# A change to a kernel

A Trainium2 kernel in raw Bass. Each change is traced through the code before it is run; then its result is given, and at the end why.

## The inputs

From the reference program:

~~~python
D_MODEL = 1024
BATCH = 1
SEQ = 256
DEPTH = 2
N_META = 16
LEAD = 128
PAD = LEAD - N_META
Q_BLOCK = 128
CHUNK = 64
EPS = 1e-6
NEG_INF = -1e30
MLA_HEADS = 8
MLA_Q_LORA = 256
MLA_KV_LORA = 128
MLA_NOPE = 64
MLA_ROPE = 32
MLA_V = 64
MLA_QK = MLA_NOPE + MLA_ROPE
MLA_VW = MLA_HEADS * MLA_V
ROPE_THETA = 10000.0
GLA_HEADS = 4
GLA_DK = 64
GLA_DV = 128
GLA_KW = GLA_HEADS * GLA_DK
GLA_VW = GLA_HEADS * GLA_DV
GLA_GATE_RANK = 16
GLA_GATE_NORM = 16.0
HGRN_HEADS = 4
HGRN_DK = 128
HGRN_DV = 128
HGRN_KW = HGRN_HEADS * HGRN_DK
HGRN_VW = HGRN_HEADS * HGRN_DV
N_BRANCH = 3
IN_SPLITS = (MLA_Q_LORA, MLA_KV_LORA, MLA_ROPE, GLA_KW, GLA_KW, GLA_VW, GLA_GATE_RANK, GLA_VW, HGRN_KW, HGRN_KW, HGRN_VW, HGRN_VW, N_BRANCH * D_MODEL)
IN_COLS = sum(IN_SPLITS)
D_FF = 2816
N_EXPERTS = 8
TOP_K = 2
D_EXPERT = 3584
MOE_BLOCK = 128
N_DENSE = (DEPTH + 1) // 2
N_MOE = DEPTH // 2
kernel_name = 'hybrid_mla_gla_hgrn2_moe_block'
~~~

The reference program's inputs, by name, type and shape:

~~~text
x: float32 [1, 256, 1024]
meta_tokens: float32 [16, 1024]
attn_norm: float32 [2, 1024]
w_in: float32 [2, 1024, 7088]
mla_cq_norm: float32 [2, 256]
w_mla_uq: float32 [2, 256, 768]
mla_ckv_norm: float32 [2, 128]
w_mla_ukv: float32 [2, 128, 1024]
mla_q_norm: float32 [2, 96]
mla_k_norm: float32 [2, 96]
w_gla_g2: float32 [2, 16, 256]
b_gla_g: float32 [2, 256]
gla_o_norm: float32 [2, 128]
hgrn_lower_bounds: float32 [2, 512]
hgrn_o_norm: float32 [2, 128]
w_mla_o: float32 [2, 512, 1024]
w_gla_o: float32 [2, 512, 1024]
w_hgrn_o: float32 [2, 512, 1024]
w_out: float32 [2, 1024, 1024]
ffn_norm: float32 [2, 1024]
w_ff_gate: float32 [1, 1024, 2816]
w_ff_up: float32 [1, 1024, 2816]
w_ff_down: float32 [1, 2816, 1024]
w_router: float32 [1, 1024, 8]
b_router: float32 [1, 8]
w_exp_gate: float32 [1, 8, 1024, 3584]
w_exp_up: float32 [1, 8, 1024, 3584]
w_exp_down: float32 [1, 8, 3584, 1024]
~~~

## The kernel

This version passes the check below. Parts that the changes do not touch are left out, as marked.

~~~python
from contextlib import ExitStack
import concourse.bass as bass
import numpy as np
from concourse import mybir
F32, F32R, I32 = mybir.dt.float32, mybir.dt.float32r, mybir.dt.int32
ALU = mybir.AluOpType
ACT = mybir.ActivationFunctionType
AX = mybir.AxisListType
P = 128
D = 1024
KD = D // P
META = 16
SEQ = 256
T = META + SEQ
DEPTH = 2
EPS = 1e-6
NEG = -1e30
GUARD = 40.0
HEADS, NOPE, ROPE, VDIM = 8, 64, 32, 64
QK = NOPE + ROPE
CH = 64
NCH = 5
LP = NCH * CH
OFF = CH - META
GLA_DK = 64
FF = 2816
NF = FF // P
NE = 8
DE = 3584
SWAP = np.roll(np.arange(ROPE), ROPE // 2)
COL = dict(dq=0, dkv=256, kr=384, gq=416, gk=672, gv=928, gd=1440, r=1456,
           hq=1968, hf=2480, hi=2992, hg=3504, gate=4016)
BLOCKS = ((0, META), (META, P), (META + P, P))
RAW, HI, LOOK, LOOK_LO = 6, 4, 3, 2
MRAW, MHI, MLOOK = 7, 6, 4
EC = 512
N_BL = DE // EC
GU = 4 * N_BL
N_DN = DE // P // 2
ITEM = GU + N_DN
NEXT_AT, LOCATE_AT, GATHER_AT = 11, 13, 34
OWN = 9
PCOL = {}
def param_columns():
    at = 0
    for name, n in (("attn", 8), ("ffn", 8), ("cq", 2), ("ckv", 1), ("qn", 1), ("kn", 1), ("bg", 2),
                    ("glao", 1), ("hgrno", 1), ("lb", 4)):
        PCOL[name] = at
        at += n
    return at
NPAR = param_columns()
def chunk_cols(c):
    if c == 0:
        return slice(OFF, CH), slice(0, META)
    return slice(c * CH, (c + 1) * CH), slice(META + (c - 1) * CH, META + c * CH)
def live(layer, kind):
    return slice(META if layer == DEPTH - 1 and kind in ("gate", "r", "hg", "wo", "wout") else 0, T)
def layer_jobs(layer):
    def run(kind, *which):
        return [(kind, i) for i in which]
# ... lines 61 to 70 left out
def ff_jobs(layer):
    jobs = []
    for f in range(NF):
        jobs += [("fg", f), ("fu", f)]
    jobs += [("fd", 3 * m + j) for m in range(8) for j in range(3)]
    return [(layer, k, i) for k, i in jobs]
def tile_shape(kind, i):
    if kind == "wo":
        return 4, 256
    if kind == "fd":
        return min(8, NF - 8 * (i % 3)), P
    return KD, P
# ... lines 83 to 109 left out
def mla_steps(layer):
    out = [("ss", 0), ("vm", 0)]
    for h in range(0, HEADS, 2):
        for s in ("qk", "nrm", "sc", "rc", "pt"):
            out += [(s, h), (s, h + 1)]
        out += [("pv", h + 1)]
    return [(layer, s, i) for s, i in out + [("ot", t) for t in range(4)]]
# ... lines 117 to 132 left out
LATE = dict(ss=(0, 1), vm=(1, 0), qk=(0, 1), nrm=(0, 1), sc=(2, 1), rc=(1, 0), pt=(1, 1), pv=(0, 1),
# ... lines 134 to 158 left out
        for engine, late in zip(shares, (0, *LATE.get(s[1], (0, 0)))):
            shares[engine].setdefault(slot + late, []).append(s)
    return jobs, shares
def bass_hybrid_trunk(nc, A, out):
    jobs, shares = build_schedule()
    NG = len(jobs)
# ... lines 165 to 176 left out
    def J(layer, kind, i):
        return of_job[place[(layer, kind, i)]]
    PE_PART = {"ss", "vm", "qk", "nrm", "sc", "pt", "pv", "gz", "vt", "kt", "ds", "a", "o", "n"}
    ACT_PART = {"ss", "vm", "qk", "nrm", "sc", "rc", "pt", "ot", "gz", "pre", "scan", "mul1", "mul2", "vt", "o"}
    DVE_PART = {"ss", "qk", "nrm", "sc", "rc", "pt", "pv", "ot", "gz", "scan", "mul1", "mul2", "mul3", "kt",
# ... lines 182 to 184 left out
    MLA_NAMES = {"ss", "vm", "qk", "nrm", "sc", "rc", "pt", "pv", "ot"}
    for e, (engine, have) in enumerate(zip(shares, (PE_PART, ACT_PART, DVE_PART))):
# ... lines 187 to 191 left out
    def N(where, name, i, engine):
        return number[(where, name, i)][("pe", "act", "dve").index(engine)]
    ORDER = {1: 0, 2: 1, 0: 2}
    def mixed_by(layer, b, m):
        return 16 * layer + 8 * (ORDER[b] - 1) + m + 1
    def heads_of(unit):
        return 4 if unit % 3 == 0 else 2
    with ExitStack() as ctx:
        def sb(name, shape, dt=F32, c=ctx):
            return c.enter_context(nc.sbuf_tensor(name, shape, dt))
        def sem(name):
            return ctx.enter_context(nc.semaphore(name))
        bank = [ctx.enter_context(nc.psum_tensor(f"bank{i}", [P, 512], F32)) for i in range(8)]
# ... lines 205 to 207 left out
        C = sb("C", [P, A["consts"].shape[1]])
# ... lines 209 to 213 left out
        def gate_of(b, m):
            return (O[:, m // 4, m % 4, :], mixed[:, m, :], gt[:, m, :])[b]
# ... lines 216 to 229 left out
        UH = sb("UH", [P, KD, T], F32R, mix)
        UL = sb("UL", [P, KD, T], F32R, mix)
        ez = sb("ez", [P, 2, T], c=mix)
        tok = ExitStack()
        OH = sb("OH", [P, 4, T], F32R, tok)
        OL = sb("OL", [P, 4, T], F32R, tok)
        Q, K, G, B, X, QE, KE = (sb(n, [P, 2, LP], c=tok) for n in ("Q", "K", "G", "B", "X", "QE", "KE"))
# ... lines 237 to 239 left out
        VT = sb("VT", [P, 4, T], c=tok)
        V = sb("V", [P, 2, 512], c=tok)
        V0 = sb("V0", [META, 512], c=tok)
        KLT = sb("KLT", [P, 4, 256], c=tok)
        S = sb("S", [P, 4, 4, P], c=tok)
        AT = sb("AT", [P, 2, T], c=tok)
        AT_RT = sb("AT_RT", [P, 2, T], c=tok)
# ... lines 247 to 249 left out
        O = sb("O", [P, 2, 4, T], c=tok)
# ... lines 251 to 264 left out
        OT = sb("OT", [P, 4, T], c=tok)
        tok.close()
        dense = ExitStack()
        HH = sb("HH", [P, NF, T], F32R, dense)
        HL = sb("HL", [P, NF, T], F32R, dense)
# ... lines 270 to 276 left out
        utok = sb("utok", [P, 2, D])
# ... lines 278 to 280 left out
        ysb = sb("ysb", [P, D])
        xtok = sb("xtok", [P, D])
# ... lines 283 to 289 left out
        MC = sb("MC", [P, P * 3])
# ... lines 291 to 302 left out
        tk = sb("tk", [P, 4])
        next_row, this_row = sb("next_row", [P, 1], I32), sb("this_row", [P, 1], I32)
        next_w, this_w = sb("next_w", [P, 1]), sb("this_w", [P, 1])
        u_rows = nc.dram_tensor("u_rows", (3 * P, D), F32, kind="Internal").ap()
        y_rows = nc.dram_tensor("y_rows", (3 * P, D), F32, kind="Internal").ap()
# ... lines 308 to 327 left out
        moe_const, turned_u, turned_h = sem("moe_const"), sem("turned_u"), sem("turned_h")
        u_whole, u_hi = sem("u_whole"), sem("u_hi")
        utok_made, acc_loaded = sem("utok_made"), sem("acc_loaded")
        logits_ready, router_diff, router_exp = sem("logits_ready"), sem("router_diff"), sem("router_exp")
        logits_moved = sem("logits_moved")
        chosen, ranked, items_ready = sem("chosen"), sem("ranked"), sem("items_ready")
        sel_ready, marks_made, oh_made, located = sem("sel_ready"), sem("marks_made"), sem("oh_made"), sem("located")
        next_made, this_made, rows_landed = sem("next_made"), sem("this_made"), sem("rows_landed")
        u_stored, h_stored, y_added, rows_added = sem("u_stored"), sem("h_stored"), sem("y_added"), sem("rows_added")
        row_step = sem("row_step")
        x_gathered, xh_made, xl_made = sem("x_gathered"), sem("xh_made"), sem("xl_made")
        mhi_made, mlo_made, chunk_done = sem("mhi_made"), sem("mlo_made"), sem("chunk_done")
        first_lo_made = sem("first_lo_made")
        sg_made, h_made, h_turned, hh_made, hl_made = (
            sem("sg_made"), sem("h_made"), sem("h_turned"), sem("hh_made"), sem("hl_made"))
        y_left, y_right, item_step = sem("y_left"), sem("y_right"), sem("item_step")
        out_stored = sem("out_stored")
        class Steps:
            def __init__(self, eng, s):
                self.eng, self.s, self.n = eng, s, 0
            def __call__(self, ins):
                ins.then_inc(self.s, 1)
                self.n += 1
            def wait(self):
                self.eng.wait_ge(self.s, self.n)
        def drained(eng, o):
            eng.wait_ge(bank_free[o % 2], o // 2 + 1)
        def tile_source(layer, kind, i):
            r, c = tile_shape(kind, i)
            return A["w_dense"][place[(layer, kind, i)], :, 0:r * c].rearrange("p (r c) -> p r c", r=r), (r, c)
        def expert_chunk(e, k):
            return A["w_exp"][bass.ds(e, 1), k, :, :].rearrange("o p c -> (o p) c")
        last_out = of_job[-1]["out"]
        norm_before = {g for g, (_, k, i) in enumerate(jobs) if g and i == 0 and k in ("dq", "fg")}
# ... lines 362 to 375 left out
        def _(sp):
            sp.dma_start(vtok[0:META, 0:2, :], A["meta_tokens"].rearrange("t (k c) -> t k c", k=2)).then_inc(meta_landed, 16)
            sp.dma_start(C[:, 0:2 * P], A["consts"][:, 0:2 * P]).then_inc(meta_landed, 16)
            for half in range(2):
                f = slice(half * (D // 2), (half + 1) * (D // 2))
                sp.dma_start(x_in[:, :, f], A["x"][0, :, f].rearrange("(b p) d -> p b d", p=P)).then_inc(x_landed[half], 16)
            sp.dma_start(par[:], A["params"]).then_inc(par_landed, 16)
            for g, (layer, kind, i) in enumerate(jobs):
                if g == 2:
                    sp.dma_start(C[:, 2 * P:], A["consts"][:, 2 * P:]).then_inc(const_landed, 16)
                if kind == "gk" and i == 0:
                    if layer:
                        drained(sp, J(layer, "dq", 0)["out"] - 1)
                        drained(sp, J(layer, "dq", 0)["out"] - 2)
                    sp.dma_start(wuq[:], A["w_uq"][layer]).then_inc(small_landed, 16)
                    sp.dma_start(wukv[:], A["w_ukv"][layer]).then_inc(small_landed, 16)
                    sp.dma_start(wg2[:], A["w_gla_g2"][layer]).then_inc(small_landed, 16)
                if g >= RAW:
                    sp.wait_ge(stream_done, of_job[g - RAW]["part"] + of_job[g - RAW]["parts"])
                src, (r, c) = tile_source(layer, kind, i)
                sp.dma_start(raw[g % RAW][:, 0:r * c].rearrange("p (r c) -> p r c", r=r), src).then_inc(landed[g % RAW], 16)
            last_wo = J(DEPTH - 1, "wo", 3)
            sp.wait_ge(stream_done, last_wo["part"] + last_wo["parts"])
            sp.wait_ge(mix_done, 16 * DEPTH)
            sp.dma_start(MC[:], A["moe_consts"]).then_inc(moe_const, 16)
            sp.dma_start(wr[:], A["w_router"][0].rearrange("(k p) e -> p k e", p=P)).then_inc(moe_const, 16)
            sp.dma_start(brb[:], A["b_router"][0:1, :].broadcast_to([P, NE])).then_inc(moe_const, 16)
            def load_chunk(e, k):
                sp.dma_start(mraw[k % MRAW][:], expert_chunk(e, k)).then_inc(mlanded[k % MRAW], 16)
            for k in range(MRAW):
                load_chunk(0, k)
            sp.wait_ge(zeroed, 2)
            sp.dma_start(u_rows[SEQ:SEQ + P, :], xtok[:]).then_inc(u_stored, 16)
            sp.dma_start(y_rows[SEQ:SEQ + P, :], xtok[:]).then_inc(h_stored, 16)
            sp.wait_ge(utok_made, 4)
            sp.dma_start(u_rows[0:SEQ, :].rearrange("(b p) d -> p b d", p=P), utok[:]).then_inc(u_stored, 16)
            sp.wait_ge(acc_loaded, 4)
            sp.dma_start(y_rows[0:SEQ, :].rearrange("(b p) d -> p b d", p=P), acc[:]).then_inc(h_stored, 16)
            sp.wait_ge(items_ready, 2)
            n_items = sp.value_load(nit_i[0:1, 0:1], min_val=1, max_val=12)
            n_before = sp.value_load(nit_i[0:1, 1:2], min_val=0, max_val=11)
            with nc.Fori(0, n_before, engines=bass.OrderedEngineSet([sp.engine]), hint_back_edge=True) as i:
                e = sp.value_load(it_i[0:1, bass.ds(i, 1)], min_val=0, max_val=NE - 1)
                for k in range(MRAW, ITEM):
                    sp.wait_ge(chunk_done, i * ITEM + (k - MRAW + 1))
                    load_chunk(e, k)
                e = sp.value_load(it_i[0:1, bass.ds(i + 1, 1)], min_val=0, max_val=NE - 1)
                for k in range(MRAW):
                    sp.wait_ge(chunk_done, i * ITEM + (ITEM + k - MRAW + 1))
                    load_chunk(e, k)
            e = sp.value_load(it_i[0:1, bass.ds(n_before, 1)], min_val=0, max_val=NE - 1)
            for k in range(MRAW, ITEM):
                sp.wait_ge(chunk_done, n_before * ITEM + (k - MRAW + 1))
                load_chunk(e, k)
            sp.wait_ge(y_added, n_items * 16)
            sp.dma_start(out[0].rearrange("(p r) d -> p (r d)", p=P),
                         y_rows[0:SEQ, :].rearrange("(p r) d -> p (r d)", p=P)).then_inc(out_stored, 16)
            sp.wait_ge(out_stored, 16)
        @block.gpsimd
        def _(pool):
            for g, (layer, kind, i) in enumerate(jobs):
                if g in squares_at and squares_at[g][1]:
                    phase, m = squares_at[g]
                    pool.wait_ge(norm_sq, KD * phase + m + 1)
                    if m > 1:
                        pool.wait_ge(sq_added, (KD - 2) * (phase - 1) + m - 1)
                    pool.tensor_tensor(gt[:, 0, :], gt[:, 0, :], gt[:, m, :], ALU.add).then_inc(sq_added, 1)
                if kind == "wo" and ORDER[i // 4] > 0:
                    for half in range(2):
                        b, m = i // 4, 2 * (i % 4) + half
                        o = J(layer, kind, i)["out"] + half
                        drained(pool, o)
                        drained(pool, J(layer, "wo", 4 + i % 4)["out"] + half)
                        if ORDER[b] == 2:
                            pool.wait_ge(mix_done, mixed_by(layer, 2, m))
                        c = live(layer, kind)
                        pool.tensor_tensor(mixed[:, m, c], mixed[:, m, c], gate_of(b, m)[:, c], ALU.add).then_inc(mix_done, 1)
            pool.wait_ge(norm_r, len(norm_before) + 2)
            pool.memset(xtok[:], 0.0).then_inc(zeroed, 1)
            pool.wait_ge(mhi_made, 1)
            pool.tensor_tensor(mlo[0][:], mraw[0][:], mhi[0][:].bitcast(F32), ALU.subtract).then_inc(first_lo_made, 1)
            pool.wait_ge(items_ready, 2)
            n_before = pool.value_load(nit_i[0:1, 1:2], min_val=0, max_val=11)
            pool.wait_ge(u_stored, 32)
            pool.wait_ge(h_stored, 32)
            pool.sem_inc(rows_added, 1)
            def next_rows(i):
                pool.wait_ge(next_made, i + 2)
                pool.wait_ge(x_gathered, i * 2 + 2)
                pool.sem_inc(row_step, 1)
                pool.indirect_dma_start(xtok[:], None, u_rows[:],
                                        bass.IndirectOffsetOnAxis(next_row[:, 0:1], 0)).then_inc(rows_landed, 16)
            def add_rows(i):
                pool.wait_ge(y_left, i + 2)
                pool.wait_ge(y_right, i + 2)
                pool.sem_inc(row_step, 1)
                pool.indirect_dma_start(y_rows[:], bass.IndirectOffsetOnAxis(this_row[:, 0:1], 0), ysb[:], None,
                                        compute_op=ALU.add).then_inc(y_added, 16)
                pool.wait_ge(y_added, i * 16 + 16)
                pool.sem_inc(rows_added, 1)
            with nc.Fori(0, n_before, engines=bass.OrderedEngineSet([pool.engine]), hint_back_edge=True) as i:
                next_rows(i)
                add_rows(i)
            next_rows(n_before)
            for k in range(MLOOK - 1):
                pool.wait_ge(chunk_done, n_before * ITEM + (ITEM + k - MRAW + 1))
                pool.memset(mraw[k % MRAW][:], 0.0).then_inc(mlanded[k % MRAW], 16)
            add_rows(n_before)
        @block.scalar
        def _(act):
            st = Steps(act, act_step)
            A_ = nc.scalar.activation
            def split_hi(g):
                layer, kind, i = jobs[g]
                n = tile_source(layer, kind, i)[1]
                n = n[0] * n[1]
                act.wait_ge(landed[g % RAW], 16 * (g // RAW + 1))
                if g >= HI:
                    act.wait_ge(stream_done, of_job[g - HI]["part"] + of_job[g - HI]["parts"])
                A_(hi[g % HI][:, 0:n], raw[g % RAW][:, 0:n], ACT.Copy).then_inc(hi_made, 1)
            def square(phase, m):
                if phase == 0:
                    act.wait_ge(h_loaded, m + 1)
                else:
                    drained(act, norm_after[phase] + m)
                A_(gt[:, m, :], hT[:, m, :], ACT.Square).then_inc(norm_sq, 1)
            def norm(phase, split=True):
                if phase:
                    square(phase, KD - 1)
                act.wait_ge(norm_sum, phase + 1)
                st(A_(rr[:], bank[2][:, 0:T], ACT.Ln, bias=eps[:, 0:1], scale=1.0 / D))
                st.wait()
                A_(rr[:], rr[:], ACT.Exp, scale=-0.5).then_inc(norm_r, 1)
                for k in range(KD if split else 0):
                    act.wait_ge(u_whole, KD * phase + k + 1)
                    A_(UH[:, k, :], mixed[:, k, :], ACT.Copy).then_inc(u_hi, 1)
            def sigmoid(x, ps, made, read):
                A_(x, ps, ACT.Relu, bias=guard[:, 0:1]).then_inc(read[0], 1)
                act.wait_ge(*read)
                st(A_(x, x, ACT.Exp, bias=guard[:, 0:1], scale=-1.0))
                st.wait()
                st(A_(x, x, ACT.Ln, bias=1.0))
                st.wait()
                A_(x, x, ACT.Exp, scale=-1.0).then_inc(made, 1)
            def evacuate(g):
                layer, kind, i = jobs[g]
# ... lines 522 to 529 left out
                if kind in ("dq", "dkv"):
                    t = i if kind == "dq" else 2
                    st(A_(dqT[:, t, :], ps, ACT.Copy))
                    A_(gt[:, t, :], ps, ACT.Square).then_inc(free, 1)
                elif kind == "gq":
                    A_(Q[:, i, OFF:LP], ps, ACT.Copy, scale=GLA_DK ** -0.5).then_inc(free, 1)
                elif kind == "gd":
                    st(A_(gdT[:], ps[0:16], ACT.Copy))
# ... lines 538 to 540 left out
                elif kind == "v":
                    A_(VT[:, i if i < 4 else (i - 4) % 2, :], ps, ACT.Copy).then_inc(free, 1)
                elif kind == "f":
                    sigmoid(X[:, i % 2, OFF:LP], ps, f_sig, (free, o // 2 + 1))
# ... lines 545 to 559 left out
            def mixture_hi(g):
                layer, kind, i = jobs[g]
                if kind == "wo" and ORDER[i // 4] == 2:
                    for m in (2 * i, 2 * i + 1):
                        act.wait_ge(mix_done, mixed_by(layer, 0, m))
                        c = live(layer, kind)
                        A_(UH[:, m, c], mixed[:, m, c], ACT.Copy).then_inc(mixed_hi, 1)
            def mla(layer, name, i):
                p = i % 2
# ... lines 569 to 571 left out
                if name == "ss":
                    st(A_(rin[:, 0, :], bank[2][:, 0:T], ACT.Ln, bias=eps[:, 0:1], scale=1.0 / 256))
                    st(A_(rin[:, 1, :], bank[3][:, 0:T], ACT.Ln, bias=eps[:, 0:1], scale=1.0 / 128))
                    st.wait()
                    A_(rin, rin, ACT.Exp, scale=-0.5).then_inc(mla_act, 1)
                elif name == "vm":
                    st(A_(vtok[0:META, 0, :], bank[4][0:META, :], ACT.Copy))
                    st(A_(vtok[:, 1, :], bank[5][:], ACT.Copy))
                    A_(vtok[:, 2, :], bank[2][:], ACT.Copy).then_inc(mla_act, 1)
                elif name == "qk":
                    if i >= 2:
# ... lines 583 to 585 left out
                elif name == "nrm":
                    st(A_(qsq[:, p, 0, :], Ma[0:QK, 0:T], ACT.Ln, bias=eps[0:QK, 0:1], scale=1.0 / QK))
                    st(A_(qsq[:, p, 1, :], Mb[0:QK, 0:T], ACT.Ln, bias=eps[0:QK, 0:1], scale=1.0 / QK))
                    st.wait()
                    A_(qsq[:, p, :, :], qsq[:, p, :, :], ACT.Exp, scale=-0.5).then_inc(mla_act, 1)
                elif name == "sc":
                    act.wait_ge(mla_dve, N(layer, "sc", i, "dve"))
# ... lines 593 to 596 left out
                elif name == "rc":
# ... lines 598 to 600 left out
                    A_(pr[0:META, p, 416:432], pr[0:META, p, 416:432], ACT.Copy,
                       scale=sm[0:META, p, 2:3]).then_inc(mla_act, 1)
                elif name == "pt":
                    A_(ptf[:, p, :], Mb[:, 0:384], ACT.Copy).then_inc(mla_act, 1)
                elif name == "ot":
                    act.wait_ge(mla_dve, N(layer, "pv", 2 * i + 1, "dve"))
                    act.wait_ge(stream_done, J(layer, "wo", 11)["part"] + 2)
                    A_(OH[:, i, :], OT[:, i, :], ACT.Copy).then_inc(mla_act, 1)
            def la(unit, name, i):
                scale = 1.0 / 16 if unit % 3 == 0 else 1.0
                layer = unit // 3
                L = bank[6 + i % 2]
# ... lines 613 to 624 left out
                elif name == "scan":
                    act.wait_ge(la_dve, N(unit, "scan", 0, "dve"))
                    st(A_(QE[:], X[:], ACT.Exp, scale=scale))
                    A_(KE[:], X[:], ACT.Exp, scale=-scale).then_inc(la_act, 1)
                elif name == "mul1":
                    act.wait_ge(la_act, N(unit, "scan", 0, "act"))
                    A_(X[:], B[:], ACT.Exp, scale=scale).then_inc(la_act, 1)
                elif name == "mul2":
                    act.wait_ge(la_dve, N(unit, "mul2", 0, "dve"))
                    st(A_(dec[:], B[:].rearrange("p t (c j) -> p t c j", j=CH)[:, :, :, CH - 1], ACT.Exp, scale=scale))
                    A_(X[:], X[:], ACT.Exp, scale=scale).then_inc(la_act, 1)
                elif name == "vt":
                    act.wait_ge(la_psum, N(unit, name, i, "pe"))
                    w = heads_of(unit) * P
                    if i == 0:
                        A_(V0[:, 0:w], L[0:META, 0:w], ACT.Copy).then_inc(la_act, 1)
                    else:
                        A_(V[:, i - 1, 0:w], L[:, 0:w], ACT.Copy).then_inc(la_act, 1)
                elif name == "o":
                    act.wait_ge(la_psum, N(unit, name, i, "pe"))
# ... lines 645 to 649 left out
                    st.wait()
                    A_(rl[:, i % 2, :], rl[:, i % 2, :], ACT.Exp, scale=-0.5).then_inc(la_act, 1)
            act.preload_act_table_set("natural_log_exp_and_others")
            for m in range(KD):
# ... lines 654 to 660 left out
            for g in range(NG):
# ... lines 662 to 668 left out
                for half in range(2):
# ... lines 670 to 675 left out
                    for s in shares["act"].get(2 * g + half, ()):
                        if s[1] in ACT_PART:
                            (mla if s[1] in MLA_NAMES else la)(*s)
            norm(phase, False)
            def expert_hi(k, landings):
                act.wait_ge(mlanded[k % MRAW], landings)
                A_(mhi[k % MHI][:], mraw[k % MRAW][:], ACT.Copy).then_inc(mhi_made, 1)
            def gathered_hi(first):
                for half in range(2):
                    act.wait_ge(x_gathered, first + half)
                    A_(xh[:, 4 * half:4 * half + 4, :].rearrange("p k s -> p (k s)"), bank[4 + half][:],
                       ACT.Copy).then_inc(xh_made, 1)
            for k in range(2):
                expert_hi(k, 16)
            for b in range(2):
                for half in range(2):
                    for n, (made, turned, to) in enumerate(((utok_made, turned_u, utok), (acc_loaded, turned_h, acc))):
                        act.wait_ge(turned, 2 * b + half + 1)
                        A_(to[:, b, half * 512:(half + 1) * 512], bank[2 * n + half][:], ACT.Copy).then_inc(made, 1)
            act.wait_ge(router_diff, 1)
            A_(top[:, :, 2], top[:, :, 2], ACT.Exp).then_inc(router_exp, 1)
            for k in range(2, MLOOK - 1):
                expert_hi(k, 16)
            act.wait_ge(items_ready, 2)
            n_items = act.value_load(nit_i[0:1, 0:1], min_val=1, max_val=12)
            act.sem_inc(sg_made, 1)
            act.sem_inc(y_left, 1)
            gathered_hi(1)
            with nc.Fori(0, n_items, engines=bass.OrderedEngineSet([act.engine]), hint_back_edge=True) as i:
                act.preload_act_table_set("silu_and_others")
                expert_hi(MLOOK - 1, i * (ITEM // MRAW) * 16 + 16)
                for k in range(ITEM):
                    act.wait_ge(chunk_done, i * ITEM + (k + 1))
                    if k % 4 == 1 and k < GU:
                        act.wait_ge(h_made, i * N_BL + (k // 4 + 1))
                        A_(sg[:], bank[0][:], ACT.Silu).then_inc(sg_made, 1)
                    if k % 4 == 2 and 6 <= k <= GU + 2:
                        j = (k - 6) // 4
                        act.wait_ge(h_turned, i * N_BL + (j + 1))
                        A_(hh[:, 4 * j:4 * j + 4, :].rearrange("p f s -> p (f s)"), bank[6][:],
                           ACT.Copy).then_inc(hh_made, 1)
                    if k == GATHER_AT + 1:
                        gathered_hi(i * 2 + 3)
                    if k == ITEM - 1:
                        act.wait_ge(this_made, i + 1)
                        act.wait_ge(rows_added, i + 1)
                        A_(ysb[:, 0:512], bank[2][:], ACT.Copy, scale=this_w[:, 0:1]).then_inc(y_left, 1)
                    if k < ITEM - 1:
                        n = k + MLOOK
                        expert_hi(n % ITEM, (i * (ITEM // MRAW) + (n // MRAW + 1)) * 16)
        @block.vector
        def _(dve):
            st = Steps(dve, dve_step)
            E = nc.vector
            TT, TS, STT, CP = E.tensor_tensor, E.tensor_scalar, E.scalar_tensor_tensor, E.tensor_copy
            def split_lo(g):
                layer, kind, i = jobs[g]
                n = tile_source(layer, kind, i)[1]
                n = n[0] * n[1]
                dve.wait_ge(hi_made, g + 1)
                TT(lo[g % RAW][:, 0:n], raw[g % RAW][:, 0:n], hi[g % HI][:, 0:n].bitcast(F32),
                   ALU.subtract).then_inc(lo_made, 1)
            def norm(phase, gain, split):
                dve.wait_ge(norm_r, phase + 1)
                for k in range(KD + 2 if split else KD):
                    if k < KD:
                        STT(mixed[:, k, :], hT[:, k, :], gain[:, k:k + 1], rr[:], ALU.mult, ALU.mult).then_inc(u_whole, 1)
                    if split and k >= 2:
                        m = k - 2
                        dve.wait_ge(u_hi, KD * phase + m + 1)
                        TT(UL[:, m, :], mixed[:, m, :], UH[:, m, :].bitcast(F32), ALU.subtract).then_inc(u_ready, 1)
            def polish(roots):
                for r, a, x, n in roots:
                    st(STT(a, r, -0.5 / n, r, ALU.mult, ALU.mult))
                st.wait()
                for r, a, x, n in roots:
                    st(STT(a, x, EPS * n, a, ALU.add, ALU.mult))
                st.wait()
                for r, a, x, n in roots:
                    st(STT(r, a, 1.5, r, ALU.add, ALU.mult))
                st.wait()
            def zero_pads():
                for t in (Q, K, G):
                    st(E.memset(t[:, :, 0:OFF], 0.0))
                st(E.memset(AT[:], 0.0))
                st(E.memset(KLT[:], 0.0))
                st(E.memset(rl[:], 0.0))
# ... lines 763 to 817 left out
            def finish(g):
# ... lines 819 to 826 left out
                if kind == "f":
# ... lines 828 to 833 left out
                    st.wait()
                    TS(K[:, t, OFF:LP], x, -1.0, 1.0, ALU.mult, ALU.add).then_inc(f_ready, 1)
                elif kind == "q":
                    dve.wait_ge(exp_made, j["exp"] + 1)
# ... lines 838 to 910 left out
            def la(unit, name, i):
                layer, u = divmod(unit, 3)
                L = bank[6 + i % 2]
# ... lines 914 to 992 left out
                elif name == "n":
                    dve.wait_ge(la_psum, N(unit, name, i, "pe"))
                    g = par[:, layer, PCOL["glao" if u == 0 else "hgrno"]:][:, 0:1]
                    where = O[:, 0, i, :] if u == 0 else O[:, 1, 2 * (u - 1) + i, :]
                    TS(where, L[:, 0:T], g, None, ALU.mult).then_inc(la_dve, 1)
            st(E.memset(guard[:], GUARD))
            E.memset(eps[:], EPS).then_inc(zeroed, 1)
# ... lines 1000 to 1025 left out
            st.wait()
            TS(lbp[:, :, 1, :], lbp[:, :, 0, :], -1.0, 1.0, ALU.mult, ALU.add).then_inc(lb_ready, 1)
            phase = 1
            for g in range(NG):
# ... lines 1030 to 1044 left out
            norm(phase, gains[phase], False)
            def expert_lo(k, made):
                dve.wait_ge(mhi_made, made)
                TT(mlo[k % MRAW][:], mraw[k % MRAW][:], mhi[k % MHI][:].bitcast(F32),
                   ALU.subtract).then_inc(mlo_made, 1)
            dve.wait_ge(logits_ready, 1)
            lgT = oh[0:NE].rearrange("p b t -> p (b t)")
            CP(lgT, bank[4][0:NE, 0:SEQ]).then_inc(logits_moved, 1)
            dve.wait_ge(logits_ready, 2)
            dve.wait_ge(moe_const, 48)
            R = lambda n: rt[:, n, :, :]
# ... lines 1056 to 1059 left out
            def pick_first(which, values, eq, sel):
                st(E.tensor_reduce(top[:, :, which:which + 1], values, AX.X, ALU.max))
                st.wait()
                st(TT(eq, values, top[:, :, which:which + 1].broadcast_to([P, 2, NE]), ALU.is_equal))
                st.wait()
                for b in range(2):
                    st(E.tensor_tensor_scan(tmp[:, b, :], eq[:, b, :], eq[:, b, :], 0.0, ALU.add, ALU.bypass))
                st.wait()
                st(STT(sel, tmp, 1.0, eq, ALU.is_equal, ALU.mult))
                st.wait()
# ... lines 1070 to 1087 left out
            st.wait()
            st(STT(gs, start.rearrange("p (o e) -> p o e", o=1).broadcast_to([P, 2, NE]), float(P),
                   bank[5][:, 0:16].rearrange("p (b e) -> p b e", b=2), ALU.mult, ALU.add))
            st.wait()
# ... lines 1092 to 1095 left out
            for b in range(2):
                st(TS(ohs[:, 0, b, :], iota, slot[:, b, 0:1], None, ALU.is_equal))
            st.wait()
            for b in range(2):
                ins = STT(sel[:, b, :], iota, slot[:, b, 1:2], ohs[:, 0, b, :].bitcast(F32), ALU.is_equal, ALU.add)
                if b == 0:
                    st(ins)
                else:
                    ins.then_inc(sel_ready, 1)
            def gathered_lo(first):
                for half in range(2):
                    dve.wait_ge(xh_made, first + half)
                    TT(xl[:, 4 * half:4 * half + 4, :].rearrange("p k s -> p (k s)"), bank[4 + half][:],
                       xh[:, 4 * half:4 * half + 4, :].rearrange("p k s -> p (k s)").bitcast(F32),
                       ALU.subtract).then_inc(xl_made, 1)
# ... lines 1111 to 1117 left out
            st.wait()
            TS(it_i[:], item_f[:], float(NE - 1), None, ALU.min).then_inc(items_ready, 1)
            st(CP(nit_i[:, 0:1], end[0:1, NE - 1:NE]))
            TS(nit_i[:, 1:2], end[0:1, NE - 1:NE], 1.0, None, ALU.subtract).then_inc(items_ready, 1)
            dve.wait_ge(router_exp, 1)
            st(TS(top[:, :, 3], top[:, :, 2], 1.0, None, ALU.add))
            st.wait()
            st(E.reciprocal(w12[:, :, 0], top[:, :, 3]))
            st.wait()
            st(TT(w12[:, :, 1], w12[:, :, 0], top[:, :, 2], ALU.mult))
            st.wait()
            w_by_choice = w12[:].rearrange("p b n -> p n b")
            st(CP(marks[:, :, :, 0], w_by_choice))
            for b in range(2):
                st(TS(ohs[:, 1, b, :], iota, slot[:, b, 1:2], None, ALU.is_equal))
            st.wait()
            TT(marks[:, :, :, 1], w_by_choice, marks[:, :, :, 0].bitcast(F32), ALU.subtract).then_inc(oh_made, 1)
            dve.sem_inc(h_made, 1)
            dve.sem_inc(hl_made, 1)
            dve.sem_inc(y_right, 1)
            dve.wait_ge(items_ready, 2)
            n_items = dve.value_load(nit_i[0:1, 0:1], min_val=1, max_val=12)
            dve.wait_ge(first_lo_made, 1)
            dve.sem_inc(mlo_made, 1)
            gathered_lo(1)
            for k in range(1, MLOOK - 1):
                expert_lo(k, k + 1)
            dve.wait_ge(located, 1)
            st(CP(tk[:], bank[7][:, 0:4]))
            st.wait()
            st(TT(next_w[:], tk[:, 0:1], tk[:, 1:2], ALU.add))
            st(STT(tk[:, 2:3], tk[:, 3:4], no_spare, tk[:, 2:3], ALU.mult, ALU.add))
            st.wait()
            TS(next_row[:], tk[:, 2:3], spare, None, ALU.add).then_inc(next_made, 1)
            with nc.Fori(0, n_items, engines=bass.OrderedEngineSet([dve.engine]), hint_back_edge=True) as i:
                expert_lo(MLOOK - 1, i * ITEM + MLOOK)
                m = 0
                def own(ins):
                    nonlocal m
                    ins.then_inc(item_step, 1)
                    m += 1
                def own_wait():
                    dve.wait_ge(item_step, i * OWN + m)
                for k in range(ITEM):
                    dve.wait_ge(chunk_done, i * ITEM + (k + 1))
                    if k % 4 == 3 and k < GU:
                        j = k // 4
                        dve.wait_ge(sg_made, i * N_BL + (j + 2))
                        dve.wait_ge(hl_made, i * N_BL + (j + 1))
                        TT(hs[:], sg[:], bank[1][:], ALU.mult).then_inc(h_made, 1)
                    if k % 4 == 2 and 6 <= k <= GU + 2:
# ... lines 1169 to 1173 left out
                    if k == NEXT_AT:
                        own(TS(slot[:, :, 0:2], slot[:, :, 0:2], float(P), None, ALU.subtract))
                        own_wait()
                        for n in range(2):
                            for b in range(2):
                                ins = TS(ohs[:, n, b, :], iota, slot[:, b, n:n + 1], None, ALU.is_equal)
                                if n + b < 2:
                                    own(ins)
                                else:
                                    ins.then_inc(oh_made, 1)
                        dve.wait_ge(rows_added, i + 1)
                        own(CP(this_row[:], next_row[:]))
                        CP(this_w[:], next_w[:]).then_inc(this_made, 1)
                        own_wait()
                    if k == LOCATE_AT + 1:
                        dve.wait_ge(located, i + 2)
                        dve.wait_ge(this_made, i + 1)
                        own(CP(tk[:], bank[7][:, 0:4]))
                        own_wait()
                        own(TT(next_w[:], tk[:, 0:1], tk[:, 1:2], ALU.add))
                        own(STT(tk[:, 2:3], tk[:, 3:4], no_spare, tk[:, 2:3], ALU.mult, ALU.add))
                        own_wait()
                        own(TS(next_row[:], tk[:, 2:3], spare, None, ALU.add))
                        own_wait()
                        dve.sem_inc(next_made, 1)
                    if k == GATHER_AT + 1:
                        gathered_lo(i * 2 + 3)
                    if k == ITEM - 1:
                        TS(ysb[:, 512:D], bank[3][:], this_w[:, 0:1], None, ALU.mult).then_inc(y_right, 1)
                    if k < ITEM - 1:
                        expert_lo((k + MLOOK) % ITEM, i * ITEM + (k + MLOOK + 1))
                assert m == OWN
        @block.tensor
        def _(pe):
            MM, TR = pe.matmul, pe.transpose
            def norm(phase):
                for k in range(KD) if phase == 0 else (KD - 2, KD - 1):
                    if phase == 0 and k == 0:
                        pe.wait_ge(h_loaded, KD)
                    ins = sum_squares(phase, k)
                ins.then_inc(norm_sum, 1)
            def sum_squares(phase, m):
                if phase and m < KD - 1:
                    pe.wait_ge(sq_added, (KD - 2) * phase)
                    return MM(bank[2][:, 0:T], ones, gt[:, 0, :], start=True, stop=False)
                pe.wait_ge(norm_sq, KD * phase + m + 1)
                return MM(bank[2][:, 0:T], ones, gt[:, m, :], start=m == 0, stop=m == KD - 1)
            def product(ps, g, k, row, xh_, xl_, first, last, c0=0):
                h, l = hi[g % HI][:, c0:c0 + P], lo[g % RAW][:, c0:c0 + P]
                MM(ps, h, xh_, start=first, stop=False)
                MM(ps, h, xl_, start=False, stop=False)
                return MM(ps, l, xh_, start=False, stop=last)
            def stream(g, half):
                layer, kind, i = jobs[g]
# ... lines 1228 to 1320 left out
            def la(unit, name, i):
                layer, u = divmod(unit, 3)
                L = bank[6 + i % 2]
# ... lines 1324 to 1445 left out
            def gather():
                for half in range(2):
                    for k in range(4):
                        for b in range(2):
                            c0 = (4 * half + k) * P
                            ins = MM(bank[4 + half][:, k * P:(k + 1) * P], utok[:, b, c0:c0 + P], sel[:, b, :],
                                     start=b == 0, stop=b == 1)
                    ins.then_inc(x_gathered, 1)
            def turn_rows():
                for half in range(2):
                    for k in range(4):
                        c0 = (4 * half + k) * P
                        ins = TR(bank[4 + half][:, k * P:(k + 1) * P], xtok[:, c0:c0 + P], ident)
                    ins.then_inc(x_gathered, 1)
            def locate():
                for n in range(2):
                    for b in range(2):
                        ins = MM(bank[7][:, 0:4], ohs[:, n, b, :], marks[:, n, b, :],
                                 start=n + b == 0, stop=n + b == 2)
                ins.then_inc(located, 1)
# ... lines 1466 to 1471 left out
            pe.wait_ge(items_ready, 2)
            n_items = pe.value_load(nit_i[0:1, 0:1], min_val=1, max_val=12)
            with nc.Fori(0, n_items, engines=bass.OrderedEngineSet([pe.engine]), hint_back_edge=True) as i:
                for k in range(ITEM):
                    pe.wait_ge(mhi_made, i * ITEM + (k + 1))
                    h, l = mhi[k % MHI], mlo[k % MRAW]
                    if k < GU:
# ... lines 1479 to 1484 left out
                            pe.wait_ge(h_made, i * N_BL + (j + 1))
                        ps = bank[up][:]
                        for r in range(4):
                            c, kt = slice(r * EC, (r + 1) * EC), 4 * half + r
                            MM(ps, xh[:, kt, :], h[:, c], start=kt == 0, stop=False)
                            MM(ps, xl[:, kt, :], h[:, c], start=False, stop=False)
                        pe.wait_ge(mlo_made, i * ITEM + (k + 1))
                        for r in range(4):
                            c, kt = slice(r * EC, (r + 1) * EC), 4 * half + r
                            ins = MM(ps, xh[:, kt, :], l[:, c], start=False, stop=kt == KD - 1)
                    else:
                        d = k - GU
                        if d % 2 == 0:
                            pe.wait_ge(hl_made, i * N_BL + (d // 2 + 2))
                        if d == 0:
                            pe.wait_ge(y_left, i + 1)
                            pe.wait_ge(y_right, i + 1)
                        for f in range(2):
                            for n in range(2):
                                c = slice(f * D + n * 512, f * D + (n + 1) * 512)
                                ps = bank[2 + n][:]
                                MM(ps, hh[:, 2 * d + f, :], h[:, c], start=d == 0 and f == 0, stop=False)
                                MM(ps, hl[:, 2 * d + f, :], h[:, c], start=False, stop=False)
                        pe.wait_ge(mlo_made, i * ITEM + (k + 1))
                        for f in range(2):
                            for n in range(2):
                                c = slice(f * D + n * 512, f * D + (n + 1) * 512)
                                ins = MM(bank[2 + n][:], hh[:, 2 * d + f, :], l[:, c],
                                         start=False, stop=d == N_DN - 1 and f == 1)
                    ins.then_inc(chunk_done, 1)
                    if k % 4 == 1 and 5 <= k <= GU + 1:
                        j = (k - 5) // 4
# ... lines 1517 to 1524 left out
                    if k == GATHER_AT:
                        pe.wait_ge(rows_landed, i * 16 + 16)
                        turn_rows()
CONSTS = [("ident", P), ("ones", P), ("cos", T), ("smask", 432), ("cmask", P),
          ("reset", LP)]
def constants():
# ... lines 1531 to 1534 left out
    half = ROPE // 2
    inv = np.float32(10000.0) ** (-np.arange(half, dtype=np.float32) / np.float32(half))
    ang = np.arange(T, dtype=np.float32)[None, :] * inv[:, None].astype(np.float32)
    c["cos"][NOPE:QK] = np.concatenate([np.cos(ang)] * 2)
    c["cos"][QK:P] = np.concatenate([-np.sin(ang), np.sin(ang)])
    for c0, q0, n in ((0, META + P, T), (T, META, META + P), (T + META + P, 0, META)):
        c["smask"][:, c0:c0 + n] = np.where(np.arange(n)[None, :] <= q0 + p[:, None], 0, NEG)
    j, i = np.arange(CH)[:, None], np.arange(CH)[None, :]
    c["cmask"][0:CH, 0:CH] = j <= i
    c["cmask"][CH:P, CH:P] = j <= i
    c["reset"][:] = (np.arange(LP) % CH != 0)[None, :]
    out = np.concatenate([c[n] for n, _ in CONSTS], 1).astype(np.float32)
    moe = np.concatenate([np.tile(np.arange(P)[None, :], (P, 1)), p[:, None] < p[None, :],
# ... lines 1548 to 1552 left out
WEIGHTS = ["w_gla_g2", "w_router", "b_router"]
def expert_chunks(a):
    gu = [np.asarray(a[n])[0].reshape(NE, 2, 4, P, N_BL, EC).transpose(0, 4, 1, 3, 2, 5)
          for n in ("w_exp_gate", "w_exp_up")]
    gu = np.stack(gu, 2).reshape(NE, GU, P, 2048)
    dn = np.asarray(a["w_exp_down"])[0].reshape(NE, N_DN, 2, P, D).transpose(0, 1, 3, 2, 4).reshape(NE, N_DN, P, 2048)
    return np.ascontiguousarray(np.concatenate([gu, dn], 1))
# ... lines 1560 to 1586 left out
def kernel(**inputs):
    import concourse.bacc as _bacc
    from concourse.bass_utils import run_bass_kernel_spmd as _run
    nc = _bacc.Bacc("TRN2", target_bir_lowering=False, num_devices=1)
    arrays = {f"in_{n}": a for n, a in lay_out(inputs).items()}
    A = {n[3:]: nc.dram_tensor(n, a.shape, mybir.dt.from_np(a.dtype), kind="ExternalInput").ap()
         for n, a in arrays.items()}
    out = nc.dram_tensor("out", (1, SEQ, D), F32, kind="ExternalOutput").ap()
    bass_hybrid_trunk(nc, A, out)
    return _run(nc, [arrays], core_ids=[0]).results[0]["out"]
~~~

## The check

Each version is built for the chip and then run in the instruction-level simulator with its race detector on. The run must end, and the outputs must be finite and agree with the reference within bounds. A version can fail by a data race, a semaphore race, a deadlock, NaN or inf, wrong values, a read of memory that it has not written, or a refusal by the build. The simulator fills memory that was never written with NaN and refuses most reads of bytes that still belong to an earlier tile.

## Change 1, to the kernel above

~~~diff
--- before.py
+++ after.py
@@ -340,8 +340,8 @@
         first_lo_made = sem("first_lo_made")
         sg_made, h_made, h_turned, hh_made, hl_made = (
             sem("sg_made"), sem("h_made"), sem("h_turned"), sem("hh_made"), sem("hl_made"))
-        y_left, y_right, item_step = sem("y_left"), sem("y_right"), sem("item_step")
-        out_stored = sem("out_stored")
+        y_half_made, item_step = sem("y_half_made"), sem("item_step")
+        out_stored, rows_stored, last_made = sem("out_stored"), sem("rows_stored"), sem("last_made")
         class Steps:
             def __init__(self, eng, s):
                 self.eng, self.s, self.n = eng, s, 0
@@ -427,10 +427,11 @@
             for k in range(MRAW, ITEM):
                 sp.wait_ge(chunk_done, n_before * ITEM + (k - MRAW + 1))
                 load_chunk(e, k)
-            sp.wait_ge(y_added, n_items * 16)
+            sp.wait_ge(rows_added, n_before + 1)
             sp.dma_start(out[0].rearrange("(p r) d -> p (r d)", p=P),
                          y_rows[0:SEQ, :].rearrange("(p r) d -> p (r d)", p=P)).then_inc(out_stored, 16)
             sp.wait_ge(out_stored, 16)
+            sp.wait_ge(rows_stored, 16)
         @block.gpsimd
         def _(pool):
             for g, (layer, kind, i) in enumerate(jobs):
@@ -466,8 +467,7 @@
                 pool.indirect_dma_start(xtok[:], None, u_rows[:],
                                         bass.IndirectOffsetOnAxis(next_row[:, 0:1], 0)).then_inc(rows_landed, 16)
             def add_rows(i):
-                pool.wait_ge(y_left, i + 2)
-                pool.wait_ge(y_right, i + 2)
+                pool.wait_ge(y_half_made, i * 2 + 4)
                 pool.sem_inc(row_step, 1)
                 pool.indirect_dma_start(y_rows[:], bass.IndirectOffsetOnAxis(this_row[:, 0:1], 0), ysb[:], None,
                                         compute_op=ALU.add).then_inc(y_added, 16)
@@ -476,11 +476,18 @@
             with nc.Fori(0, n_before, engines=bass.OrderedEngineSet([pool.engine]), hint_back_edge=True) as i:
                 next_rows(i)
                 add_rows(i)
-            next_rows(n_before)
+            pool.wait_ge(this_made, n_before + 1)
+            pool.wait_ge(x_gathered, n_before * 2 + 2)
+            pool.sem_inc(row_step, 1)
+            pool.indirect_dma_start(xtok[:], None, y_rows[:],
+                                    bass.IndirectOffsetOnAxis(this_row[:, 0:1], 0)).then_inc(rows_landed, 16)
             for k in range(MLOOK - 1):
                 pool.wait_ge(chunk_done, n_before * ITEM + (ITEM + k - MRAW + 1))
                 pool.memset(mraw[k % MRAW][:], 0.0).then_inc(mlanded[k % MRAW], 16)
-            add_rows(n_before)
+            pool.wait_ge(last_made, 2)
+            pool.wait_ge(out_stored, 16)
+            pool.indirect_dma_start(out[0], bass.IndirectOffsetOnAxis(this_row[:, 0:1], 0), utok[:, 0, :], None,
+                                    bounds_check=SEQ - 1, oob_is_err=False).then_inc(rows_stored, 16)
         @block.scalar
         def _(act):
             st = Steps(act, act_step)
@@ -699,7 +706,7 @@
             act.wait_ge(items_ready, 2)
             n_items = act.value_load(nit_i[0:1, 0:1], min_val=1, max_val=12)
             act.sem_inc(sg_made, 1)
-            act.sem_inc(y_left, 1)
+            act.sem_inc(y_half_made, 2)
             gathered_hi(1)
             with nc.Fori(0, n_items, engines=bass.OrderedEngineSet([act.engine]), hint_back_edge=True) as i:
                 act.preload_act_table_set("silu_and_others")
@@ -719,7 +726,9 @@
                     if k == ITEM - 1:
                         act.wait_ge(this_made, i + 1)
                         act.wait_ge(rows_added, i + 1)
-                        A_(ysb[:, 0:512], bank[2][:], ACT.Copy, scale=this_w[:, 0:1]).then_inc(y_left, 1)
+                        for half in range(2):
+                            A_(ysb[:, half * 512:(half + 1) * 512], bank[2 + half][:], ACT.Copy,
+                               scale=this_w[:, 0:1]).then_inc(y_half_made, 1)
                     if k < ITEM - 1:
                         n = k + MLOOK
                         expert_hi(n % ITEM, (i * (ITEM // MRAW) + (n // MRAW + 1)) * 16)
@@ -1134,13 +1143,12 @@
             TT(marks[:, :, :, 1], w_by_choice, marks[:, :, :, 0].bitcast(F32), ALU.subtract).then_inc(oh_made, 1)
             dve.sem_inc(h_made, 1)
             dve.sem_inc(hl_made, 1)
-            dve.sem_inc(y_right, 1)
             dve.wait_ge(items_ready, 2)
             n_items = dve.value_load(nit_i[0:1, 0:1], min_val=1, max_val=12)
             dve.wait_ge(first_lo_made, 1)
             dve.sem_inc(mlo_made, 1)
             gathered_lo(1)
-            for k in range(1, MLOOK - 1):
+            for k in range(1, MLOOK - 2):
                 expert_lo(k, k + 1)
             dve.wait_ge(located, 1)
             st(CP(tk[:], bank[7][:, 0:4]))
@@ -1150,7 +1158,8 @@
             st.wait()
             TS(next_row[:], tk[:, 2:3], spare, None, ALU.add).then_inc(next_made, 1)
             with nc.Fori(0, n_items, engines=bass.OrderedEngineSet([dve.engine]), hint_back_edge=True) as i:
-                expert_lo(MLOOK - 1, i * ITEM + MLOOK)
+                for k in (MLOOK - 2, MLOOK - 1):
+                    expert_lo(k, i * ITEM + (k + 1))
                 m = 0
                 def own(ins):
                     nonlocal m
@@ -1198,11 +1207,15 @@
                         dve.sem_inc(next_made, 1)
                     if k == GATHER_AT + 1:
                         gathered_lo(i * 2 + 3)
-                    if k == ITEM - 1:
-                        TS(ysb[:, 512:D], bank[3][:], this_w[:, 0:1], None, ALU.mult).then_inc(y_right, 1)
-                    if k < ITEM - 1:
+                    if k < ITEM - 2:
                         expert_lo((k + MLOOK) % ITEM, i * ITEM + (k + MLOOK + 1))
                 assert m == OWN
+            dve.wait_ge(rows_landed, n_items * 16)
+            dve.wait_ge(this_made, n_items)
+            dve.wait_ge(u_stored, 32)
+            for half in range(2):
+                f = slice(half * 512, (half + 1) * 512)
+                STT(utok[:, 0, f], bank[2 + half][:], this_w[:, 0:1], xtok[:, f], ALU.mult, ALU.add).then_inc(last_made, 1)
         @block.tensor
         def _(pe):
             MM, TR = pe.matmul, pe.transpose
@@ -1497,8 +1510,7 @@
                         if d % 2 == 0:
                             pe.wait_ge(hl_made, i * N_BL + (d // 2 + 2))
                         if d == 0:
-                            pe.wait_ge(y_left, i + 1)
-                            pe.wait_ge(y_right, i + 1)
+                            pe.wait_ge(y_half_made, i * 2 + 2)
                         for f in range(2):
                             for n in range(2):
                                 c = slice(f * D + n * 512, f * D + (n + 1) * 512)
~~~

### Trace

1. The hunks, in order.
 - Semaphores: `y_left` and `y_right` go; `y_half_made`, `rows_stored` and `last_made` come.
 - SP: the output store waits on `rows_added` instead of `y_added`, and `rows_stored` is awaited at the end.
 - Pool `add_rows`: one wait on `y_half_made`.
 - Pool tail: the final `u_rows` gather becomes a `y_rows` gather by `this_row` into `xtok`; the last `add_rows` becomes a scatter of `utok[:, 0, :]` into `out[0]`.
 - ACT: initial increment of 2; at k = 41 it copies banks 2 and 3 into both halves of `ysb`.
 - DVE: the `y_right` seed goes; the low splits of chunk 2 move to the item start; the `ysb` write goes; a tail of two `STT` reads banks 2 and 3, `this_w` and `xtok`, and writes `utok`.
 - PE: at d = 0 it waits on `y_half_made`.

2. Constants: N_BL = 7, GU = 28, N_DN = 14, ITEM = 42, MRAW = 7, MHI = 6, MLOOK = 4.

3. Do the `y_half_made` counts agree? The seed is 2 and each item adds 2. PE at item 0 needs 2, at item 1 needs 4, at the last item needs 2·n_before + 2, which means that every earlier item's two copies are done. `add_rows(0)` needs 4, the copies of item 0. All increments come from the ACT stream, in order. The counts close.

4. Do the low splits keep their counts? The prologue gives `mlo_made` 1 for chunk 0 (Pool's work) and 1 for chunk 1, so 2. Each item adds chunks 2 and 3 at its start, then `k < ITEM - 2` gives k = 0..39, which is chunks 4..41 and then 0 and 1 of the next item. That is 2 + 40 = 42 per item. PE's `pe.wait_ge(mlo_made, i * ITEM + (k + 1))` for k = 2 needs 3, met by the first call in the loop.
 The wait `i * ITEM + (k + 1)` on `mhi_made` gives 3 for k = 2: the ACT prologue (chunks 0..2) covers item 0, and ACT's iteration k = 40 covers later items.

5. Are slots overwritten too early by the delayed chunk 2? Its `mlo` slot is 2; the previous user was chunk 37 of the item before, done before DVE passed `chunk_done` for k = 41. Its `mhi` slot 2 is next overwritten by chunk 8, issued by ACT at k = 4 after `chunk_done` 5, and PE's chunk 2 already waited for its low part. In the last item ACT still rounds chunks 0, 1 and 2 from Pool's three memsets, while DVE uses only 0 and 1. Chunk 2's high part is simply unread. No fault here.

6. Does the last gather hang or read a stale index? Pool waits `this_made >= n_before + 1`, set at k = 11 of the last item after `rows_added >= n_before + 1`. That value is the seed 1 plus n_before calls of `add_rows`, all earlier on Pool. PE waits `rows_landed` only at k = 34, so there is no cycle. `this_row` is copied just before `this_w`, whose completion increments `this_made`; VectorE is a strict FIFO queue by the Trainium skill (TensorE page). Nothing rewrites `this_row` afterwards. The old use of `xtok` ends at `x_gathered >= 2 * n_before + 2`, the turn of item n_before − 1, or the opening `gather()` when n_before = 0.

7. Are the gathered values complete? Every earlier accumulating DMA ends with `pool.wait_ge(y_added, i * 16 + 16)`, and the initial `y_rows` stores are behind `h_stored` 32. So the rows hold the base plus all earlier items. PE then turns these rows into `xh`/`xl` for an item that does not exist; they are finite and unused.

8. Is the output ordered? SP stores all of `y_rows[0:SEQ]` into `out` after `rows_added >= n_before + 1`; during that store Pool only reads `y_rows`. The scatter waits `out_stored` 16 and `last_made` 2, so it replaces the last item's rows later. SP waits for `rows_stored` 16. Spare indices lie at SEQ and above by the rows that SP filled there; `bounds_check=SEQ - 1, oob_is_err=False` is meant to drop them. The left-out lines that define `spare` are not guessed at. SP and Pool form no cycle: SP's store precedes the scatter and needs nothing from it.

9. Who else uses `utok[:, 0, :]`? The store to `u_rows` is covered by `u_stored` 32. PE's opening `gather()` is covered because DVE's first `gathered_lo` waits `xh_made`, which follows `x_gathered`. The new `STT` takes one PSUM tensor, a `[P, 1]` scalar and one SBUF tensor, all fp32 with matching 128 × 512 shapes. That is legal, and the one PSUM input obeys the skill's limit for VectorE.

10. Who reads banks 2 and 3 after the last item's matmuls? ACT's body runs for all n_items, so at i = n_before, k = 41 it executes
 `A_(ysb[:, half * 512:(half + 1) * 512], bank[2 + half][:], ACT.Copy, ...)`
 after `chunk_done >= n_items * 42`, `this_made >= n_items` and `rows_added >= n_before + 1`. The last two are long met.
 DVE's last trip also waits `chunk_done >= n_items * 42`, then leaves the loop with `rows_landed >= n_items * 16`, `this_made >= n_items` and `u_stored >= 32`. These are long met as well, since PE could not pass k = 34 without the landing. It then issues
 `STT(utok[:, 0, f], bank[2 + half][:], this_w[:, 0:1], xtok[:, f], ...)`.

11. Does any wait separate those two readers? DVE waits on no `y_half_made`, and ACT waits on no `last_made`. `this_made`, `rows_landed` and `chunk_done` all stand before ACT's copies. The final item has no following d = 0 that would impose order, and Pool no longer waits on its copies either. Both engines are released by the same last `chunk_done` and both go bank 2, then bank 3, over all 128 partitions. With a few hundred nanoseconds per 512-column read, the accesses overlap on every ordinary schedule.
 The earlier code had ACT on bank 2 and DVE on bank 3, so this sharing is new.

12. Does read against read count? The Trainium skill (PSUM page) states that ScalarE-read with VectorE-read on one bank and quadrant raises `PSUM_COLLISION`, with mostly wrong data for the readers, and that the hardware does not arbitrate. ACT's values go to a dead `ysb`, but DVE's go to the output. A detector that tracked only pairs with a write would let this through; the printed lines do not settle that.

13. Remaining place: ACT's last write of `ysb` races with no DMA, since `rows_added` covers the last `add_rows`, and nobody reads it later.

14. Weighing. Counts, slots, DRAM order and liveness all close. The single fault is the unordered pair of ACT and DVE reads of banks 2 and 3 after the last item, met at its last chunk for any number of items. The forecast is a PSUM bank conflict, with the reservation that two reads alone might not be reported.

Verdict before the run: it fails with a data race (chance of passing: 40 in 100).

### Result

The version failed with a data race.

~~~text
PsumBankConflict: PSUM bank conflict (core 0): DVE READ(bank2) and the earlier Activation READ(bank2) both use PSUM bank 2, partitions 0-31, and nothing orders them: the earlier instruction is Activation instruction #1524 and engine DVE is only synchronized with Activation instructions through #1522.
Prior Instruction I-4047 : ACT Activation wait:S[rows_added]>=R[Activation_tmp_4043] out=[dt.float32@ysb_set:[[1024, 128], [1, 512]]] in=[dt.float32@bank2_set:[[512, 128], [1, 512]], 0, dt.float32@this_w_set:[[1, 128], [1, 1]], 0] func=ActivationFunctionType.Copy  update:S[y_half_made]++1
Current Instruction I-6739 : DVE TensorScalarPtr wait:S[u_stored]>=32 out=[dt.float32@utok_set:[[2048, 128], [1, 512]]] in=[dt.float32@bank2_set:[[512, 128], [1, 512]], dt.float32@this_w_set:[[1, 128], [1, 1]], dt.float32@xtok_set:[[1024, 128], [1, 512]]] op0=AluOpType.mult reverse0=False op1=AluOpType.add reverse1=False apply_transpose=False is_tensor_scalar_addr=False is_scalar_tensor_tensor=True is_tensor_tensor_scan=False negate_second_output=False  update:S[last_made]++1
~~~

## Trying a fix

Step 11 found this fault: Activation #1524 is the last item's `ysb` copy from bank 2, while DVE, synchronized only through #1522, reads that bank in `STT`. The bank 3 pair is equally open. One DVE wait for both final copies must precede the tail.

~~~diff
--- before.py
+++ after.py
@@ -1213,4 +1213,5 @@
             dve.wait_ge(rows_landed, n_items * 16)
             dve.wait_ge(this_made, n_items)
+            dve.wait_ge(y_half_made, n_items * 2 + 2)
             dve.wait_ge(u_stored, 32)
             for half in range(2):
~~~

The seed gives 2 and each item 2, so `n_items * 2 + 2` is reached only when ACT has finished both last copies; banks 2 and 3 are then DVE's alone. ACT's copies need `this_made`, `rows_added` and `chunk_done`, none from the DVE tail, so no cycle arises. The remaining risk is the scatter into `out[0]`, whose handling of spare rows rests on left-out lines and which a stopped run may not have reached. Chance of passing: 84 in 100.

The patched version passed the check.

The run confirms that DVE's wait for both last copies removes the conflict in the simulator; the patched version was not run on a chip. It cures the fault and keeps the change whole. It orders slightly more than the fault requires: the first `STT` reads bank 2 and needs only the first copy. "must precede the tail" is too strong: a wait inside the tail, `n_items * 2 + 1 + half` before each `STT`, orders both pairs.

## Why change 1 failed

The deciding rule is the Trainium skill's, on its PSUM page: two engines may not use one bank × quadrant at once, reads included. Before the change ACT read only `bank[2]` and DVE only `bank[3]` at the item's end, so no wait between them was needed. A chip would be harmed where the reads overlap, with `PSUM_COLLISION` and mostly wrong reader data; not run there.

The trace in hindsight. The forecast before the first run was right, though at 40 in 100 it left much room for a detector that ignores two reads. Steps 10 and 11 decided it, and step 12 supplied the rule; the result settles that step's doubt, since the checker reports a read against a read. It does not measure the overlap that step 11 expected.

Step 6 is inexact for n_before = 0: the opening `gather()` reads `utok`, not `xtok`; the reads of `xtok` before Pool's loop are SP's two stores, which Pool's waits for `u_stored` and `h_stored` 32 cover. The recounts hold: 2 + 40 = 42 low splits per item, and a PE threshold of 2·n_before + 2 at the last item.

Step 8 rested on the left-out definition of `spare`; the patched version, which keeps that scatter and its bounds, passed in the simulator. The trace named no second fault, and the run showed none.

To carry over. When a change moves a PSUM access to another engine or adds one, list every engine that may still use the same bank and quadrant, on the last loop trip too, and see that waits, direct or through other engines, order each pair, even when both only read.
